# A change to a kernel

A Trainium2 kernel in Tile. Each change is traced through the code before it is run; then its result is given, and at the end why.

## The inputs

From the reference program:

~~~python
D_MODEL = 1024
BATCH = 1
SEQ = 256
DEPTH = 2
N_MEM = 256
N_A_LAYERS = DEPTH // 2
N_B_LAYERS = DEPTH - N_A_LAYERS
QBLOCK = 128
TOK_HEADS = 12
HEAD_DIM = 64
MEM_HEADS = 4
MEM_HEAD_DIM = 64
TOK_WIDTH = TOK_HEADS * HEAD_DIM
MEM_WIDTH = MEM_HEADS * MEM_HEAD_DIM
MIX_WIDTH = TOK_WIDTH + MEM_WIDTH
MLA_Q_RANK = 256
MLA_KV_RANK = 128
MLA_NOPE = 64
MLA_ROPE = 32
MLA_V = HEAD_DIM
ROPE_THETA = 10000.0
MLA_IN = MLA_Q_RANK + MLA_KV_RANK + MLA_ROPE + MEM_WIDTH
NSA_GROUPS = 2
NSA_HPG = TOK_HEADS // NSA_GROUPS
NSA_BRANCHES = 3
CMP_LEN = 32
CMP_STRIDE = 16
CMP_HIDDEN = 256
SEL_LEN = 64
SEL_TOPK = 16
WINDOW = 512
NSA_IN = TOK_WIDTH + TOK_HEADS * NSA_BRANCHES + MEM_WIDTH
NSA_KV = NSA_BRANCHES * 2 * NSA_GROUPS * HEAD_DIM
D_FF = 2816
DN_ALPHA = (2 * DEPTH) ** 0.25
DN_BETA = (8 * DEPTH) ** -0.25
LN_EPS = 1e-5
RMS_EPS = 1e-6
NEG = -1e30
FORCE_BONUS = 1e4
N_MIXERS = 2
N_A_LAYERS_2 = (DEPTH + N_MIXERS - 1) // N_MIXERS
N_B_LAYERS_2 = DEPTH // N_MIXERS
def setup_inputs(seed=0):
    out = dict(first_inputs(seed))
    for name, value in second_inputs(seed + 1).items():
        if name != "x":
            out[name + "_2"] = value
    return out
def setup_inputs(seed=0):
    import zlib
    import numpy as np
    out = dict(_drawn_inputs(seed))
    spreads = {}
    factors = {'mla_q_norm_g': 8.0,
     'mla_kv_norm_g': 8.0,
     'cmp_pos': 3.388,
     'cmp_b1': 8.0,
     'norm_g_2': 3.07,
     'hg_norm_g_2': 8.0,
     'lru_b_a_2': 50.492,
     'lru_b_x_2': 36.223,
     'final_g_2': 8.694,
     'lru_conv_b_2': 3.328}
    for name, (base, spread) in spreads.items():
        noise = np.random.default_rng([zlib.crc32(name.encode()), seed]).standard_normal(out[name].shape)
        drawn = base * np.exp(spread * noise) if base else spread * noise
        out[name] = __import__('jax').numpy.asarray(drawn.astype(out[name].dtype))
    for name, factor in factors.items():
        out[name] = (out[name] * factor).astype(out[name].dtype)
    return out
~~~

## The kernel

This version passes the check below. Parts that the changes do not touch are left out, as marked.

~~~python
import math
from collections import deque
from contextlib import ExitStack, contextmanager
import numpy as np
import concourse.bass as bass
import concourse.tile as tile
from concourse import mybir
F32 = mybir.dt.float32
F32R = mybir.dt.float32r
U32 = mybir.dt.uint32
AF = mybir.ActivationFunctionType
ALU = mybir.AluOpType
AX = mybir.AxisListType
PSUM = bass.MemoryType.PSUM
D = 1024
T = 256
KT = 8
NF = 22
ALPHA = float(4 ** 0.25)
BIG = 1e30
NEXP = 128
TOPK = 16
LEVELS = (1, 2, 4, 8, 16, 32, 64)
VEC_PARTS = (("ln_g", 48), ("ln_b", 48), ("mla_q_norm_g", 2), ("mla_kv_norm_g", 1), ("cmp_b1", 4),
# ... lines 25 to 27 left out
VEC_AT = {}
# ... lines 29 to 32 left out
VEC_N = _n
CST_PARTS = (("ident", 128), ("iota", 128), ("dist", 256), ("causal", 256), ("cos", 256), ("sin", 256),
             ("cbias", 360), ("cmask", 30), ("lev", 128 * 7))
CST_AT = {}
# ... lines 37 to 40 left out
CST_N = _n
def alibi_slopes(n):
    def pow2(k):
        start = 2.0 ** (-8.0 / k)
        return [start ** (i + 1) for i in range(k)]
    if math.log2(n).is_integer():
        s = pow2(n)
    else:
        c = 2 ** math.floor(math.log2(n))
        s = pow2(c) + pow2(2 * c)[0::2][: n - c]
    return [float(np.float32(x)) for x in s]
SLOPES = alibi_slopes(12)
def shape_constants():
    p = np.arange(128)
    c = np.zeros((128, CST_N), np.float32)
    def put(name, a):
        at, n = CST_AT[name]
        c[:, at:at + n] = np.asarray(a, np.float64).reshape(128, n).astype(np.float32)
    put("ident", np.eye(128))
    put("iota", np.tile(np.arange(128), (128, 1)))
# ... lines 61 to 88 left out
def col_tiles(w):
    k, n = w.shape
    return w.reshape(k // 128, 128, n // 128, 128).transpose(2, 1, 0, 3)
# ... lines 92 to 156 left out
class Kernel:
    def __init__(self, ctx, tc, A, out):
        self.tc, self.nc, self.A, self.out = tc, tc.nc, A, out
        nc = self.nc
        self.cp = ctx.enter_context(tc.tile_pool(name="cst", bufs=1))
        self.rawp = ctx.enter_context(tc.tile_pool(name="raw", bufs=3))
        self.hip = ctx.enter_context(tc.tile_pool(name="hi", bufs=3))
        self.pp = ctx.enter_context(tc.tile_pool(name="ps", bufs=4, space=PSUM))
# ... lines 165 to 170 left out
        self.X = self.cp.tile([128, KT, T], F32, name="X")
        self.XH = self.cp.tile([128, KT, T], F32R, name="XH")
        self.XL = self.cp.tile([128, KT, T], F32R, name="XL")
        nc.sync.dma_start(self.X, A["xT"])
        self.VEC = self.cp.tile([128, VEC_N], F32, name="VEC")
        nc.sync.dma_start(self.VEC, A["vec"])
        self.MOD = self.cp.tile([128, 2, 48], F32, name="MOD")
# ... lines 178 to 182 left out
    def const_tile(self, name, shape, v, pool=None):
        t = (pool or self.cp).tile(shape, F32, name=name)
        self.nc.vector.memset(t, v)
        return t
    def load_const(self, name, pool=None):
        at, n = CST_AT[name]
        t = (pool or self.cp).tile([128, n], F32, name="c_" + name)
        self.nc.sync.dma_start(t, self.A["cst"][:, at:at + n])
        return t
    def vec(self, name, i, n=1):
        at = VEC_AT[name] + i
        return self.VEC[:, at:at + n]
    def ps(self, tag="mm"):
        return self.pp.tile([128, 512], F32, name="ps_" + tag, tag=tag, bufs=4)
    def lo_engine(self):
        e = self.lo_pat[self.lo_n % len(self.lo_pat)]
        self.lo_n += 1
        return self.nc.vector if e == "V" else self.nc.gpsimd
    def split(self, src, hi, lo, eng=None):
        e = self.hi_pat[self.hi_n % len(self.hi_pat)]
        self.hi_n += 1
        if e == "V":
            self.nc.vector.tensor_copy(hi, src)
        else:
            self.nc.scalar.activation(hi, src, AF.Copy)
        (eng or self.lo_engine()).tensor_tensor(lo, src, hi, op=ALU.subtract)
    @staticmethod
    def shaped(t, shape):
        t = t[:, :int(np.prod(shape))]
        names = "abcd"[:len(shape)]
        if len(shape) == 1:
            return t
        return t.rearrange(f"p ({' '.join(names)}) -> p {' '.join(names)}", **dict(zip(names[1:], shape[1:])))
    def slot(self, kind):
        s = self.seq[kind]
        p = s[self.seq_n[kind] % len(s)]
        self.seq_n[kind] += 1
        return p
    @contextmanager
    def stream(self, raw, hi):
        with self.tc.tile_pool(name="xraw", bufs=raw) as r, self.tc.tile_pool(name="xhi", bufs=hi) as h:
            self.seq = {"raw": [self.rawp] * 3 + [r] * raw, "hi": [self.hip] * 3 + [h] * hi}
            self.seq_n = {"raw": 0, "hi": 0}
            yield
        self.seq = {"raw": [self.rawp], "hi": [self.hip]}
    def wload(self, src, shape, pool=None):
        r = self.shaped((pool or self.slot("raw")).tile([128, 1024], F32, name="raw", tag="raw"), shape)
        self.nc.sync.dma_start(r, src)
        return r
    def wsplit(self, src, shape):
        raw = self.wload(src, shape)
        p = self.slot("hi")
        hi = self.shaped(p.tile([128, 1024], F32R, name="hi", tag="hi"), shape)
        lo = self.shaped(p.tile([128, 1024], F32R, name="lo", tag="lo"), shape)
        self.split(raw, hi, lo)
        return hi, lo
    def mm3(self, out, w, x, first, last):
        mm = self.nc.tensor.matmul
        mm(out, w[0], x[0], start=first, stop=False)
        mm(out, w[0], x[1], start=False, stop=False)
        mm(out, w[1], x[0], start=False, stop=last)
    def linear(self, out, wsrc, kt, xin, chunk=8):
        k0 = 0
        while k0 < kt:
            n = min(chunk, kt - k0)
            hi, lo = self.wsplit(wsrc[:, k0:k0 + n, :], (n, 128))
            for k in range(n):
                kk = k0 + k
                self.mm3(out, (hi[:, k], lo[:, k]), (xin[0][:, kk], xin[1][:, kk]), kk == 0, kk == kt - 1)
            k0 += n
    @property
    def xin(self):
        return (self.XH, self.XL)
    def fill(self, n=1):
        for _ in range(n):
            if self.fills:
                self.fills.popleft()()
    def drain_fills(self):
        while self.fills:
            self.fills.popleft()()
    def split_x(self):
        for k in range(KT):
            self.split(self.X[:, k], self.XH[:, k], self.XL[:, k])
    def rstd(self, pool, var, eps):
        nc = self.nc
        sd = pool.tile([128, T], F32, name="sd", tag="sd", bufs=1)
        nc.scalar.activation(sd, var, AF.Sqrt, bias=eps)
        r = pool.tile([128, T], F32, name="rs", tag="rs", bufs=1)
        nc.vector.reciprocal(r, sd)
        return r
    def resid_sum(self, pool, k, ps):
        nc = self.nc
        X = self.X
        nc.vector.scalar_tensor_tensor(X[:, k], X[:, k], ALPHA, ps, op0=ALU.mult, op1=ALU.add)
        if k == 0:
            self.S = pool.tile([128, T], F32, name="S", tag="S", bufs=1)
        elif k == 1:
            nc.vector.tensor_add(self.S, X[:, 0], X[:, 1])
        else:
            nc.vector.tensor_add(self.S, self.S, X[:, k])
    def layer_norm(self, pool, l, n, split=True):
        nc, X = self.nc, self.X
        mu = self.ps("ax")[:, :T]
        nc.tensor.matmul(mu, self.ONED, self.S, start=True, stop=True)
        var = self.ps("ax")[:, :T]
        for q in range(4):
            xs = X[:, 2 * q:2 * q + 2]
            nc.vector.tensor_sub(xs, xs, mu[:, None, :].to_broadcast([128, 2, T]))
            sq = pool.tile([128, 2, T], F32, name="sq", tag="sq", bufs=2)
# ... lines 292 to 303 left out
    def ffn(self, l, i, split=True):
        nc, tc = self.nc, self.tc
        li = 2 * l + i
        with tc.tile_pool(name="ffn", bufs=2) as pool, self.stream(5, 4):
            AH = pool.tile([128, NF, T], F32R, name="AH", bufs=1)
            AL = pool.tile([128, NF, T], F32R, name="AL", bufs=1)
            for j in range(NF):
# ... lines 311 to 313 left out
                sg = pool.tile([128, T], F32, name="sg")
                nc.scalar.activation(sg, p[:, :T], AF.Silu)
                act = pool.tile([128, T], F32, name="act")
# ... lines 317 to 325 left out
    def softmax(self, pool, sc, bias, scale, n, gate=None):
        nc = self.nc
        z = pool.tile([128, T], F32, name="z", tag="z", bufs=3)
        st = pool.tile([128, 4], F32, name="st", tag="st", bufs=4)
        nc.vector.tensor_tensor_reduce(z[:, :n], sc, bias, -scale, 3e38, op0=ALU.add, op1=ALU.min,
                                       accum_out=st[:, 0:1])
        P = pool.tile([128, T], F32, name="P", tag="P", bufs=3)
        nc.scalar.activation(P[:, :n], z[:, :n], AF.Exp, scale=-1.0, bias=st[:, 0:1], accum_out=st[:, 1:2])
        nc.vector.tensor_scalar(st[:, 1:2], st[:, 1:2], 1e-30, None, op0=ALU.max)
        nc.vector.reciprocal(st[:, 2:3], st[:, 1:2])
        if gate is None:
# ... lines 337 to 340 left out
    def causal_pt(self, pool, score, bias, scale, gates):
        nc = self.nc
        pt = self.ps("ax")
        for a in range(2):
# ... lines 345 to 347 left out
            P = self.softmax(pool, sc[:, :n], bias[:, T - n:], scale, n, gates[a])
            for b in range(a + 1):
                dst = pt[:, 256:384] if b == 1 else pt[:, a * 128:(a + 1) * 128]
                nc.tensor.transpose(dst, P[:, b * 128:(b + 1) * 128], self.ident)
        PT = pool.tile([128, 384], F32, name="PT", tag="PT", bufs=4)
        nc.scalar.activation(PT, pt[:, :384], AF.Copy)
        return PT
    def mem_kv(self, pool, l):
        nc = self.nc
        km = pool.tile([128, 2, T], F32, name=f"km{l}", bufs=1)
        vm = pool.tile([128, 2, T], F32, name=f"vm{l}", bufs=1)
        def kpart(j):
            p = self.ps("ax")
            self.linear(p[:, :T], self.A["memk"][l, j], KT, self.mem)
            nc.scalar.activation(km[:, j], p[:, :T], AF.Copy)
# ... lines 363 to 380 left out
    def mem_attention(self, pool, l, qm, mixout):
        nc = self.nc
        km, vm = self.memkv[l]
        for h in range(4):
# ... lines 385 to 389 left out
            for a in range(2):
                sc = self.ps("mm")
                nc.tensor.matmul(sc[:, :T], qm[bs, i, a * 128:a * 128 + 128], km[bs, i], start=True, stop=True)
                P = self.softmax(pool, sc[:, :T], self.zero[:, :T], 0.125, T)
# ... lines 394 to 396 left out
            PT = pool.tile([128, 512], F32, name="PM", tag="PM", bufs=2)
# ... lines 398 to 403 left out
    def split_ps(self, p, hi, lo):
        self.nc.scalar.activation(hi, p, AF.Copy)
        self.nc.vector.tensor_tensor(lo, p, hi, op=ALU.subtract)
    def out_proj(self, pool, l, mix):
        for k in range(KT):
            p = self.ps()
            self.linear(p[:, :T], self.A["wout"][l, k], KT, mix)
            self.resid_sum(pool, k, p[:, :T])
        self.layer_norm(pool, l, 1)
    def rms_lat(self, pool, src, gains, n, ones, name):
        nc = self.nc
        ms = self.ps("ax")[:, :T]
        for i in range(n):
            sq = pool.tile([128, T], F32, name="sql", tag="sql", bufs=2)
# ... lines 418 to 420 left out
        nh = pool.tile([128, n, T], F32R, name=name + "h", bufs=1)
        nl = pool.tile([128, n, T], F32R, name=name + "l", bufs=1)
# ... lines 423 to 426 left out
    def rotate(self, pool, ps, out):
        nc = self.nc
        t = pool.tile([128, T], F32, name="rt", tag="rt", bufs=2)
        nc.vector.tensor_tensor(t, ps[:, T:], self.sin, op=ALU.mult)
        nc.vector.tensor_tensor(out, ps[:, :T], self.cos, op=ALU.mult)
        nc.gpsimd.tensor_tensor(out, out, t, op=ALU.add)
    def mla(self, l):
        nc, tc, A = self.nc, self.tc, self.A
        with tc.tile_pool(name="mla", bufs=1) as pool, self.stream(2, 2):
# ... lines 436 to 440 left out
            ckv = pool.tile([128, 1, T], F32, name="ckv")
            cq = pool.tile([128, 2, T], F32, name="cq")
            qm = pool.tile([128, 2, T], F32, name="qm")
            kr = pool.tile([128, T], F32, name="kr")
# ... lines 445 to 462 left out
            kn = pool.tile([128, 6, T], F32, name="kn")
            v = pool.tile([128, 2, 768], F32, name="v")
# ... lines 465 to 484 left out
            qn = pool.tile([128, 6, T], F32, name="qn")
            qr = pool.tile([128, 3, T], F32, name="qr")
# ... lines 487 to 499 left out
            mixh = pool.tile([128, KT, T], F32R, name="mixh")
            mixl = pool.tile([128, KT, T], F32R, name="mixl")
            for h in range(12):
                i, b, r = h // 2, 64 * (h % 2), 32 * (h % 4)
                bs, rs = slice(b, b + 64), slice(r, r + 32)
                def score(out, a, n):
                    ts = slice(a * 128, a * 128 + 128)
                    nc.tensor.matmul(out, qn[bs, i, ts], kn[bs, i, :n], start=True, stop=False)
                    nc.tensor.matmul(out, qr[rs, h // 4, ts], kr[rs, :n], start=False, stop=True)
                PT = self.causal_pt(pool, score, causal, 96 ** -0.5, (None, None))
# ... lines 510 to 518 left out
    def nsa_kv(self, pool):
        nc, A = self.nc, self.A
        kk = pool.tile([128, 2, T], F32, name="kk", bufs=1)
        vv = pool.tile([128, 2, T], F32, name="vv", bufs=1)
        kc = pool.tile([128, 16], F32, name="kc", bufs=1)
        vc = pool.tile([128, 2, 64], F32, name="vc", bufs=1)
        csm = pool.tile([128, 288], F32, name="csm", bufs=1)
        nc.sync.dma_start(csm, A["csm"])
        tp = pool
        for j in range(2):
            zz = tp.tile([128, 2, T + 16], F32, name="zz", tag="zz", bufs=1)
# ... lines 530 to 534 left out
            blk = tp.tile([128, 16, 2, 15], F32, name="blk", tag="blk", bufs=1)
# ... lines 536 to 542 left out
            bh = tp.tile([128, 16, 30], F32R, name="bh", tag="bh", bufs=1)
            bl = tp.tile([128, 16, 30], F32R, name="bl", tag="bl", bufs=1)
            b2 = blk.rearrange("p a g n -> p a (g n)")
            self.split(b2, bh, bl)
            hid = tp.tile([128, 2, 30], F32, name="hid", tag="hid", bufs=2)
# ... lines 548 to 586 left out
    def nsa(self, l):
        nc, tc, A = self.nc, self.tc, self.A
        kk, vv, kc, vc = self.nsakv
        with tc.tile_pool(name="nsa", bufs=1) as pool, self.stream(2, 2):
# ... lines 591 to 593 left out
            wg = pool.tile([128, KT, 36], F32, name="wg")
            nc.sync.dma_start(wg, A["nsag"])
            gate = pool.tile([128, 2, 36], F32, name="gate")
# ... lines 597 to 602 left out
            q = pool.tile([128, 8, T], F32, name="q")
# ... lines 604 to 608 left out
            PcT = pool.tile([128, 3, T], F32, name="PcT")
            for a in range(2):
                zc = pool.tile([128, 12, 15], F32, name="zc", tag="zc", bufs=2)
# ... lines 612 to 621 left out
                mx = pool.tile([128, 12, 2], F32, name="mx", tag="mx", bufs=2)
                nc.vector.tensor_reduce(mx[:, :, 0], zc, axis=AX.X, op=ALU.max)
                nc.vector.tensor_tensor(zc, zc, mx[:, :, 0:1].to_broadcast([128, 12, 15]), op=ALU.subtract)
                nc.scalar.activation(zc, zc, AF.Exp, scale=0.125)
                cm = cmask[:, 15 * a:15 * a + 15]
                nc.vector.tensor_tensor(zc, zc, cm[:, None, :].to_broadcast([128, 12, 15]), op=ALU.mult)
                nc.vector.tensor_reduce(mx[:, :, 0], zc, axis=AX.X, op=ALU.add)
                nc.vector.tensor_scalar(mx[:, :, 0], mx[:, :, 0], 1e-30, None, op0=ALU.max)
                nc.vector.reciprocal(mx[:, :, 1], mx[:, :, 0])
                g0 = gate[:, a].rearrange("p (h b) -> p h b", b=3)[:, :, 0]
                nc.vector.tensor_tensor(mx[:, :, 1], mx[:, :, 1], g0, op=ALU.mult)
                Pc = pool.tile([128, 12, 32], F32, name="Pc", tag="Pc", bufs=2)
# ... lines 634 to 641 left out
            mixh = pool.tile([128, KT, T], F32R, name="mixh")
            mixl = pool.tile([128, KT, T], F32R, name="mixl")
            for i in range(6):
                o = self.ps("mm")
                for g in range(2):
                    h = 6 * g + i
                    gs = slice(64 * g, 64 * g + 64)
                    bias = pool.tile([128, T], F32, name="ab", tag="ab", bufs=2)
# ... lines 650 to 652 left out
                    for b in range(2):
                        def score(out, a, n):
                            nc.tensor.matmul(out, q[gs, i, a * 128:a * 128 + 128], kk[gs, b, :n],
                                             start=True, stop=True)
                        gs_ = [gate[:, a, 3 * h + 1 + b:3 * h + 2 + b] for a in range(2)]
                        PT = self.causal_pt(pool, score, bias, 0.125, gs_)
# ... lines 659 to 664 left out
    def plan_ada(self, pool):
        nc = self.nc
        cb = pool.tile([128, D], F32, name="cb", bufs=1)
# ... lines 668 to 670 left out
        def one(l, j):
            w = self.wload(self.A["ada"][l, j], (D,), self.adap)
            nc.vector.scalar_tensor_tensor(w, w, 1.0, cb, op0=ALU.mult, op1=ALU.mult,
                                           accum_out=self.MOD[:, l, j:j + 1])
        for l in range(2):
            for j in range(48):
                self.fills.append(lambda l=l, j=j: one(l, j))
    def finish_ada(self):
        nc = self.nc
        nc.vector.tensor_tensor(self.MOD, self.MOD, self.vec("b_ada_2", 0, 96).rearrange("p (l j) -> p l j", j=48),
                                op=ALU.add)
        self.AC = self.cp.tile([128, 2, 2, KT], F32, name="AC")
        for l in range(2):
            for i in range(2):
                nc.vector.scalar_tensor_tensor(self.AC[:, l, i], self.MOD[:, l, 24 * i + 8:24 * i + 16], 1.0,
                                               self.vec("norm_g_2", (2 * l + i) * 8, 8), op0=ALU.add, op1=ALU.mult)
    def rms_mod(self, pool, l, i):
        nc, X = self.nc, self.X
        r = self.rms_all(pool)
        for k in range(KT):
            t = pool.tile([128, T], F32, name="hm", tag="hm", bufs=2)
            nc.vector.scalar_tensor_tensor(t, X[:, k], self.AC[:, l, i, k:k + 1], r, op0=ALU.mult, op1=ALU.mult)
            sh = self.MOD[:, l, 24 * i + k:24 * i + k + 1]
            nc.scalar.activation(self.XH[:, k], t, AF.Identity, bias=sh)
            nc.vector.tensor_scalar(t, t, sh, None, op0=ALU.add)
            self.lo_engine().tensor_tensor(self.XL[:, k], t, self.XH[:, k], op=ALU.subtract)
    def rms_all(self, pool):
        nc, X = self.nc, self.X
        ms = self.ps("ax")[:, :T]
        for k in range(KT):
            sq = pool.tile([128, T], F32, name="sqx", tag="sqx", bufs=2)
            nc.scalar.activation(sq, X[:, k], AF.Square)
            nc.tensor.matmul(ms, self.ONED, sq, start=k == 0, stop=k == KT - 1)
        return self.rstd(pool, ms, self.eps6)
    def gated_resid(self, l, i, k, ps):
        g = self.MOD[:, l, 24 * i + 16 + k:24 * i + 17 + k]
        self.nc.vector.scalar_tensor_tensor(self.X[:, k], ps, g, self.X[:, k], op0=ALU.mult, op1=ALU.add)
    def hgrn(self, l):
        nc, tc, A = self.nc, self.tc, self.A
        with tc.tile_pool(name="hg", bufs=1) as pool, self.stream(2, 1):
# ... lines 711 to 714 left out
            v = pool.tile([128, 2, D], F32, name="v")
# ... lines 716 to 723 left out
                            m = nc.tensor.matmul
                            m(p[a], self.XH[:, q, ts], hi[:, k], start=q == 0, stop=False)
                            m(p[a], self.XH[:, q, ts], lo[:, k], start=False, stop=False)
                            m(p[a], self.XL[:, q, ts], hi[:, k], start=False, stop=q == 7)
                for a in range(2):
                    nc.scalar.activation(v[:, a, n * 512:n * 512 + 512], p[a], AF.Copy)
            O = pool.tile([128, KT, T], F32, name="O")
            for pr in range(4):
                Q = pool.tile([128, 2, 2, T], F32, name="Q", tag="Q", bufs=2)
                K = pool.tile([128, 2, 2, T], F32, name="K", tag="K", bufs=2)
                q = pool.tile([128, 2, T], F32, name="q", tag="q", bufs=2)
                f = pool.tile([128, 2, 2, T], F32, name="f", tag="f", bufs=2)
                p = self.ps()
                for s in range(2):
                    self.linear(p[:, s * T:(s + 1) * T], A["hgin"][6 * pr + s], KT, self.xin)
                nc.scalar.activation(q.rearrange("p a b -> p (a b)"), p, AF.Copy)
                for d in range(2):
                    p = self.ps()
                    for s in range(2):
                        self.linear(p[:, s * T:(s + 1) * T], A["hgin"][6 * pr + 2 + 2 * d + s], KT, self.xin)
                    nc.scalar.activation(f[:, d].rearrange("p a b -> p (a b)"), p, AF.Sigmoid)
                    for s in range(2):
                        h = 2 * pr + s
                        nc.vector.tensor_scalar(f[:, d, s], f[:, d, s], lb[:, 5, h:h + 1], lb[:, 4, h:h + 1],
                                                op0=ALU.mult, op1=ALU.add)
                    nc.vector.tensor_scalar(K[:, d], f[:, d], -1.0, 1.0, op0=ALU.mult, op1=ALU.add)
                for d in range(2):
                    nc.vector.tensor_tensor(Q[:, 1 - d], q, f[:, d], op=ALU.mult)
                AT = pool.tile([128, 2, 2, T], F32, name="AT", tag="AT", bufs=2)
                ks = pool.tile([128, 2, T], F32, name="ks", tag="ks", bufs=1)
                nc.gpsimd.tensor_tensor(ks, K[:, 0], K[:, 1], op=ALU.add)
                pd = self.ps("ax")
                for s in range(2):
                    for a in range(2):
                        ts = slice(a * 128, a * 128 + 128)
                        nc.tensor.matmul(pd[:, (2 * s + a) * 128:(2 * s + a + 1) * 128], ks[:, s, ts], q[:, s, ts],
                                         start=True, stop=True)
                for s in range(2):
                    for a in range(2):
                        nc.scalar.activation(AT[:, s, a, a * 128:a * 128 + 128],
                                             pd[:, (2 * s + a) * 128:(2 * s + a + 1) * 128], AF.Copy)
                E = f
                for li, h in enumerate(LEVELS):
                    nb = T // (2 * h)
                    pl = self.ps("ax")
                    def mixed(X, s, a):
                        ap0 = X[:, 0, s, a * 128:a * 128 + 128]
                        n = 64 // h
                        base = ap0.ap
                        return bass.AP(tensor=ap0.tensor, offset=ap0.offset,
                                       ap=[list(base[0]), [2 * h, n], [2 * T + h, 2], [1, h]])
                    def half(x, par):
                        return x.rearrange("p s (b two h) -> p (s b) two h", two=2, h=h)[:, :, par]
                    KC = pool.tile([128, 2, T], F32, name="KC", tag="KC", bufs=2)
                    for par in range(2):
                        nc.scalar.activation(half(KC, par), half(K[:, par], par), AF.Copy)
                    for s in range(2):
                        for a in range(2):
                            nc.tensor.matmul(pl[:, (2 * s + a) * 128:(2 * s + a + 1) * 128],
                                             KC[:, s, a * 128:a * 128 + 128], mixed(Q, s, a), start=True, stop=True)
                    mk = lev[:, li].bitcast(U32)
                    for s in range(2):
                        for a in range(2):
                            nc.vector.copy_predicated(AT[:, s, a, a * 128:a * 128 + 128], mk,
                                                      pl[:, (2 * s + a) * 128:(2 * s + a + 1) * 128])
                    nQ = pool.tile([128, 2, 2, T], F32, name="Q", tag="Q", bufs=2)
                    e = [E[:, d] for d in range(2)] if h == 1 else E
                    eb = [x.rearrange("p s (b two) -> p (s b) two", two=2) for x in e]
                    for dst, src, par, oth, eng in (
                            (nQ[:, 1], Q[:, 1], 1, eb[0][:, :, 0:1], nc.vector),
                            (nQ[:, 0], Q[:, 0], 0, eb[1][:, :, 1:2], nc.vector),
                            (K[:, 0], K[:, 0], 0, eb[0][:, :, 1:2], nc.vector),
                            (K[:, 1], K[:, 1], 1, eb[1][:, :, 0:1], nc.gpsimd)):
                        eng.tensor_tensor(half(dst, par), half(src, par), oth.to_broadcast([128, 2 * nb, h]), op=ALU.mult)
                    for d in range(2):
                        nc.vector.tensor_copy(half(nQ[:, d], 1 - d), half(Q[:, d], 1 - d))
                    nE = []
                    for d in range(2):
                        t = pool.tile([128, T], F32, name=f"E{d}", tag=f"E{d}", bufs=2)
                        tt = t[:, :2 * nb].rearrange("p (s b) -> p s b", s=2)
                        nc.vector.tensor_tensor(tt,
                                                e[d].rearrange("p s (b two) -> p s b two", two=2)[:, :, :, 0],
                                                e[d].rearrange("p s (b two) -> p s b two", two=2)[:, :, :, 1],
                                                op=ALU.mult)
                        nE.append(tt)
                    E = nE
                    Q = nQ
                px = self.ps("ax")
                for s in range(2):
                    nc.tensor.matmul(px[:, 2 * s * 128:(2 * s + 1) * 128], K[:, 0, s, 0:128], Q[:, 1, s, 128:256],
                                     start=True, stop=True)
                    nc.tensor.matmul(px[:, (2 * s + 1) * 128:(2 * s + 2) * 128], K[:, 1, s, 128:256],
                                     Q[:, 0, s, 0:128], start=True, stop=True)
                for s in range(2):
                    nc.scalar.activation(AT[:, s, 0, 128:256], px[:, 2 * s * 128:(2 * s + 1) * 128], AF.Copy)
                    nc.scalar.activation(AT[:, s, 1, 0:128], px[:, (2 * s + 1) * 128:(2 * s + 2) * 128], AF.Copy)
                po = self.ps("ax")
                for s in range(2):
                    h = 2 * pr + s
                    for a in range(2):
                        nc.tensor.matmul(po[:, s * T:(s + 1) * T], v[:, a, h * 128:h * 128 + 128], AT[:, s, a],
                                         start=a == 0, stop=a == 1)
                nc.scalar.activation(O[:, 2 * pr:2 * pr + 2].rearrange("p a b -> p (a b)"), po, AF.Copy)
            G = pool.tile([128, KT, T], F32, name="G")
            for i in range(4):
                p = self.ps()
                for s in range(2):
                    self.linear(p[:, s * T:(s + 1) * T], A["hgin"][24 + 2 * i + s], KT, self.xin)
                nc.scalar.activation(G[:, 2 * i:2 * i + 2].rearrange("p a b -> p (a b)"), p, AF.Silu)
            yh = pool.tile([128, KT, T], F32R, name="yh")
            yl = pool.tile([128, KT, T], F32R, name="yl")
            for h in range(KT):
                sq = pool.tile([128, T], F32, name="sqo", tag="sqo", bufs=2)
                nc.scalar.activation(sq, O[:, h], AF.Square)
                ms = self.ps("ax")[:, :T]
                nc.tensor.matmul(ms, o128, sq, start=True, stop=True)
                r = self.rstd(pool, ms, self.eps6)
                nc.vector.scalar_tensor_tensor(O[:, h], O[:, h], self.vec("hg_norm_g_2", h), r,
                                               op0=ALU.mult, op1=ALU.mult)
                nc.gpsimd.tensor_tensor(O[:, h], O[:, h], G[:, h], op=ALU.mult)
                self.split(O[:, h], yh[:, h], yl[:, h])
            for k in range(KT):
                p = self.ps()
                self.linear(p[:, :T], A["hgout"][k], KT, (yh, yl))
                self.gated_resid(l, 0, k, p[:, :T])
    def prepare(self):
        nc = self.nc
        lb = self.lb = self.cp.tile([128, 6, 8], F32, name="lb")
        raw = self.vec("hg_lb_2", 0, 8)
        nc.vector.tensor_sub(lb[:, 0], raw, raw)
        nc.scalar.activation(lb[:, 1], lb[:, 0], AF.Exp)
        nc.vector.reciprocal(lb[:, 2], lb[:, 1])
        nc.vector.tensor_tensor(lb[:, 3], lb[:, 1], lb[:, 2], op=ALU.mult)
        nc.vector.tensor_sub(lb[:, 4], lb[:, 3], lb[:, 3])
        nc.vector.tensor_scalar(lb[:, 5], lb[:, 4], -1.0, 1.0, op0=ALU.mult, op1=ALU.add)
        lam = self.vec("lru_lam_2", 0, 16)
        w = self.sp = self.cp.tile([128, 6, 16], F32, name="spw")
        nc.scalar.activation(w[:, 0], lam, AF.Abs)
        nc.scalar.activation(w[:, 0], w[:, 0], AF.Exp, scale=-1.0)
        nc.vector.tensor_scalar(w[:, 1], w[:, 0], 2.0, None, op0=ALU.add)
        nc.vector.reciprocal(w[:, 2], w[:, 1])
        nc.vector.tensor_tensor(w[:, 1], w[:, 0], w[:, 2], op=ALU.mult)
        nc.vector.tensor_tensor(w[:, 2], w[:, 1], w[:, 1], op=ALU.mult)
        nc.vector.memset(w[:, 3], 1.0 / 17)
        for n in (15, 13, 11, 9, 7, 5, 3, 1):
            nc.vector.tensor_tensor(w[:, 3], w[:, 3], w[:, 2], op=ALU.mult)
            nc.vector.tensor_scalar(w[:, 3], w[:, 3], 1.0 / n, None, op0=ALU.add)
        nc.vector.scalar_tensor_tensor(w[:, 3], w[:, 3], 2.0, w[:, 1], op0=ALU.mult, op1=ALU.mult)
        nc.vector.tensor_scalar(w[:, 4], lam, -1.0, 0.0, op0=ALU.mult, op1=ALU.max)
        nc.vector.tensor_tensor(w[:, 3], w[:, 3], w[:, 4], op=ALU.add)
        nc.vector.tensor_scalar(w[:, 4], w[:, 3], 4.0, None, op0=ALU.mult)
        nc.vector.tensor_scalar(w[:, 5], w[:, 3], -8.0, None, op0=ALU.mult)
    def accumulate(self, acc, hi, lo, xh, xl, first, last):
        m = self.nc.tensor.matmul
        for k in range(KT):
            o = acc[k // 2][:, (k % 2) * T:(k % 2 + 1) * T]
            m(o, hi[:, k], xh, start=first and k % 2 == 0, stop=False, skip_group_check=True)
            m(o, hi[:, k], xl, start=False, stop=False, skip_group_check=True)
            m(o, lo[:, k], xh, start=False, stop=last and k % 2 == 1, skip_group_check=True)
    def lru(self, l):
        nc, tc, A = self.nc, self.tc, self.A
        with tc.tile_pool(name="lru", bufs=1) as pool, self.stream(3, 3):
            w = self.sp
            self.rms_mod(pool, l, 0)
            xc = pool.tile([128, KT, T], F32, name="xc")
            xch = pool.tile([128, KT, T], F32R, name="xch")
            xcl = pool.tile([128, KT, T], F32R, name="xcl")
            cw = lambda j, k: self.vec("lru_conv_w_2", 8 * j + k)
            for i in range(4):
                p = self.ps()
                for s in range(2):
                    self.linear(p[:, s * T:(s + 1) * T], A["lruin"][2 * i + s], KT, self.xin)
                for s in range(2):
                    k = 2 * i + s
                    ps = p[:, s * T:(s + 1) * T]
                    nc.scalar.activation(xc[:, k], ps, AF.Identity, scale=cw(2, k), bias=self.vec("lru_conv_b_2", k))
                    for j, o in ((0, -2), (1, -1), (3, 1)):
                        d0, d1 = max(0, -o), T - max(0, o)
                        nc.vector.scalar_tensor_tensor(xc[:, k, d0:d1], ps[:, d0 + o:d1 + o], cw(j, k),
                                                       xc[:, k, d0:d1], op0=ALU.mult, op1=ALU.add)
                    self.split(xc[:, k], xch[:, k], xcl[:, k])
            R = pool.tile([128, 2, KT, T], F32, name="R")
            IG = pool.tile([128, 2, KT, T], F32, name="IG")
            HS = pool.tile([128, 2, KT, T], F32, name="HS")
            self.hi_pat = "V"
            S = []
            for b in range(4):
                for d in range(2):
                    hi, lo = self.wsplit(A["lrug"][b, d], (2, 2, 2, 128))
                    for gt in range(2):
                        p = self.ps("ax")
                        for n in range(2):
                            for k in range(2):
                                self.mm3(p[:, n * T:(n + 1) * T], (hi[:, gt, n, k], lo[:, gt, n, k]),
                                         (xch[:, 2 * b + k], xcl[:, 2 * b + k]), k == 0, k == 1)
                        dst = (R, IG)[gt]
                        bias = ("lru_b_a_2", "lru_b_x_2")[gt]
                        for n in range(2):
                            k = 2 * b + n
                            c = 8 * d + k
                            nc.scalar.activation(dst[:, d, k], p[:, n * T:(n + 1) * T], AF.Sigmoid,
                                                 bias=self.vec(bias, c))
                            S.append(dst[:, d, k])
                            if gt == 0:
                                nc.scalar.activation(HS[:, d, k], R[:, d, k], AF.Tanh, scale=w[:, 4, c:c + 1])
                    k2 = slice(2 * b, 2 * b + 2)
                    nc.gpsimd.tensor_tensor(IG[:, d, k2], IG[:, d, k2], xc[:, k2], op=ALU.mult)
            Y = pool.tile([128, KT, T], F32, name="Y")
            yh = pool.tile([128, KT, T], F32R, name="yh")
            yl = pool.tile([128, KT, T], F32R, name="yl")
            late = pool.tile([128, 3], F32, name="late")
            def zero_after(i, x):
                nc.vector.tensor_scalar(late[:, i:i + 1], x, 0.0, 0.0, op0=ALU.max, op1=ALU.min)
            zero_after(0, S[-1][:, 0:1])
            for k in range(KT):
                for d in range(2):
                    c = 8 * d + k
                    nc.scalar.activation(R[:, d, k], R[:, d, k], AF.Exp, scale=w[:, 5, c:c + 1], bias=late[:, 0:1])
            zero_after(1, R[:, 1, KT - 1, 0:1])
            for i in range(4):
                ks = slice(2 * i, 2 * i + 2)
                for d in range(2):
                    nc.scalar.activation(HS[:, d, ks], HS[:, d, ks], AF.Sqrt, bias=late[:, 1:2])
                    if i == 3 and d == 1:
                        zero_after(2, HS[:, 1, KT - 1, 0:1])
                    nc.vector.scalar_tensor_tensor(HS[:, d, ks], R[:, d, ks], 1.0, HS[:, d, ks],
                                                   op0=ALU.add, op1=ALU.mult)
                    (nc.vector, nc.gpsimd)[d].tensor_tensor(IG[:, d, ks], IG[:, d, ks], HS[:, d, ks], op=ALU.mult)
                    rv = (lambda x: x[:, ::-1]) if d else (lambda x: x)
                    for k in range(2 * i, 2 * i + 2):
                        nc.vector.tensor_tensor_scan(rv(HS[:, d, k]), rv(R[:, d, k]), rv(IG[:, d, k]), 0.0,
                                                     op0=ALU.mult, op1=ALU.add)
                nc.vector.tensor_tensor(HS[:, 0, ks], HS[:, 0, ks], HS[:, 1, ks], op=ALU.add)
            self.lo_pat = "P"
            for i in range(4):
                p = self.ps()
                for s in range(2):
                    self.linear(p[:, s * T:(s + 1) * T], A["lruin"][8 + 2 * i + s], KT, self.xin)
                nc.scalar.activation(Y[:, 2 * i:2 * i + 2].rearrange("p a b -> p (a b)"), p, AF.Gelu_apprx_tanh,
                                     bias=late[:, 2:3])
            self.hi_pat = "A"
            self.lo_pat = "VP"
            acc = [self.ps("ax") for _ in range(4)]
            for k in range(KT):
                nc.gpsimd.tensor_tensor(HS[:, 0, k], HS[:, 0, k], Y[:, k], op=ALU.mult)
                self.split(HS[:, 0, k], yh[:, k], yl[:, k])
                hi, lo = self.wsplit(A["lruout"][k], (8, 128))
                self.accumulate(acc, hi, lo, yh[:, k], yl[:, k], k == 0, k == KT - 1)
            for k in range(KT):
                self.gated_resid(l, 0, k, acc[k // 2][:, (k % 2) * T:(k % 2 + 1) * T])
    def peer(self, l):
        nc, tc, A = self.nc, self.tc, self.A
        with ExitStack() as st:
            with tc.tile_pool(name="pmod", bufs=1) as mp:
                self.rms_mod(mp, l, 1)
            pool = st.enter_context(tc.tile_pool(name="peer", bufs=1))
            M = pool.tile([128, NEXP, T], F32, name="M")
            tail = M[:, 104:128].rearrange("p a b -> p (a b)")
            SV = [tail[:, a * 256:a * 256 + 256].rearrange("p (h j) -> p h j", j=16) for a in range(2)]
            SI = [tail[:, 512 + a * 256:768 + a * 256].rearrange("p (h j) -> p h j", j=16) for a in range(2)]
            scratch = tail[:, 1024:]
            CA = [scratch[:, i * 512:i * 512 + 256] for i in range(2)]
            CB = [scratch[:, i * 512 + 256:i * 512 + 512] for i in range(2)]
            EQ = scratch[:, 1024:3072]
            IDX = scratch[:, 3072:3840].rearrange("p (i t) -> p i t", t=T)
            HB = scratch[:, 3840:4096].rearrange("p (s h j) -> p s h j", h=8, j=16)
            QB = [scratch[:, 4096 + i * 256:4352 + i * 256] for i in range(2)]
            SB = [scratch[:, 4608 + i * 128:4736 + i * 128] for i in range(2)]
            kt = [self.wload(A["keys"][l, :, 8 * i:8 * i + 8], (8, 128)) for i in range(2)]
            def first_level(hp, sc, a):
                v = SV[a][:, hp]
                ix = SI[a][:, hp].bitcast(U32)
                s2 = SB[a]
                nc.vector.max(v[:, 0:8], sc)
                nc.vector.max_index(ix[:, 0:8], v[:, 0:8], sc)
                nc.vector.match_replace(s2, v[:, 0:8], sc, -3e38)
                nc.vector.max(v[:, 8:16], s2)
                nc.vector.max_index(ix[:, 8:16], v[:, 8:16], s2)
            sc = [None, None]
            self.lo_pat = "P"
            for hp in range(16):
                p = self.ps()
                self.linear(p[:, :T], A["wq"][l, hp], KT, self.xin)
                q = QB[hp % 2]
                nc.scalar.activation(q, p[:, :T], AF.Copy)
                for a in range(2):
                    if hp % 4 == 0:
                        sc[a] = self.ps("ax")
                    s = sc[a][:, (hp % 4) * 128:(hp % 4) * 128 + 128]
                    nc.tensor.matmul(s, q[:, a * 128:a * 128 + 128], kt[hp // 8][:, hp % 8], start=True, stop=True)
                if hp % 4 == 3:
                    for i in range(4):
                        for a in range(2):
                            first_level(hp - 3 + i, sc[a][:, i * 128:i * 128 + 128], a)
            todo = deque()
            TOP = [IDX[:, 0, a * 128:a * 128 + 128].rearrange("p (h j) -> p h j", j=16) for a in range(2)]
            POS = [IDX[:, 1, a * 128:a * 128 + 128].rearrange("p (h j) -> p h j", j=16) for a in range(2)]
            def second_level(h, a):
                ca, cb = CA[h % 2], CB[h % 2]
                s1, s2 = SV[a][:, 2 * h], SV[a][:, 2 * h + 1]
                nc.vector.tensor_tensor(ca.rearrange("p (a b) -> p a b", b=16),
                                        s1[:, :, None].to_broadcast([128, 16, 16]),
                                        s2[:, None, :].to_broadcast([128, 16, 16]), op=ALU.add)
                t, ix = TOP[a][:, h], POS[a][:, h].bitcast(U32)
                nc.vector.max(t[:, 0:8], ca)
                nc.vector.max_index(ix[:, 0:8], t[:, 0:8], ca)
                nc.vector.match_replace(cb, t[:, 0:8], ca, -3e38)
                nc.vector.max(t[:, 8:16], cb)
                nc.vector.max_index(ix[:, 8:16], t[:, 8:16], cb)
            def decode(a):
                w = IDX[:, 2, a * 128:a * 128 + 128].rearrange("p (h j) -> p h j", j=16)
                st_ = pool.tile([128, 2, 8], F32, name="gst", tag="gst", bufs=1)
                nc.vector.tensor_tensor(w, TOP[a], TOP[a][:, :, 0:1].to_broadcast([128, 8, 16]), op=ALU.subtract)
                nc.scalar.activation(w, w, AF.Exp)
                nc.vector.tensor_reduce(st_[:, 0], w, axis=AX.X, op=ALU.add)
                nc.vector.reciprocal(st_[:, 1], st_[:, 0])
                nc.vector.tensor_tensor(w, w, st_[:, 1][:, :, None].to_broadcast([128, 8, 16]), op=ALU.mult)
                pos = POS[a].bitcast(U32)
                hb = HB
                nc.vector.tensor_scalar(hb[:, 0].bitcast(U32), pos, 4, None, op0=ALU.logical_shift_right)
                nc.vector.tensor_scalar(hb[:, 1].bitcast(U32), pos, 15, None, op0=ALU.bitwise_and)
                nc.vector.tensor_copy(hb, hb.bitcast(U32))
                nc.vector.tensor_copy(SI[a], SI[a].bitcast(U32))
                e = EQ.rearrange("p (h k j) -> p h k j", k=16, j=16)
                io = self.iota[:, 0:16]
                for s in range(2):
                    src = SI[a].rearrange("p (h s) j -> p h s j", s=2)[:, :, s]
                    dst = (TOP[a], POS[a])[s]
                    for h in range(8):
                        nc.vector.tensor_tensor(e[:, h], hb[:, s, h][:, :, None].to_broadcast([128, 16, 16]),
                                                io[:, None, :].to_broadcast([128, 16, 16]), op=ALU.is_equal)
                        nc.vector.tensor_tensor(e[:, h], e[:, h], src[:, h][:, None, :].to_broadcast([128, 16, 16]),
                                                op=ALU.mult)
                    nc.vector.tensor_reduce(dst, e, axis=AX.X, op=ALU.add)
            CT = pool.tile([128, 3, T], F32, name="CT")
            def turn(a):
                p = self.ps("ax")
                for i in range(3):
                    nc.tensor.transpose(p[:, i * 128:i * 128 + 128], IDX[:, i, a * 128:a * 128 + 128], self.ident)
                nc.scalar.activation(CT[:, :, a * 128:a * 128 + 128],
                                     p[:, :384].rearrange("p (a b) -> p a b", b=128), AF.Copy)
            for a in range(2):
                for h in range(8):
                    todo.append((2.2, lambda h=h, a=a: second_level(h, a)))
                todo.append((14, lambda a=a: decode(a)))
                todo.append((0.5, lambda a=a: turn(a)))
            done = [0, 0]
            def gates(g):
                t0 = 4 * g
                ts = slice(t0, t0 + 4)
                oh = pool.tile([128, 2, 4, 128], F32, name="oh", tag="oh", bufs=2)
                io = self.iota[:, None, :].to_broadcast([128, 4, 128])
                nc.vector.tensor_tensor(oh[:, 1], io, CT[:, 1, ts][:, :, None].to_broadcast([128, 4, 128]),
                                        op=ALU.is_equal)
                for t in range(4):
                    nc.vector.tensor_scalar(oh[:, 0, t], self.iota, CT[:, 0, t0 + t:t0 + t + 1],
                                            CT[:, 2, t0 + t:t0 + t + 1], op0=ALU.is_equal, op1=ALU.mult)
                p = self.ps()
                for t in range(4):
                    nc.tensor.matmul(p[:, t * 128:t * 128 + 128], oh[:, 1, t], oh[:, 0, t], start=True, stop=True)
                pv = p.rearrange("p (t i) -> p i t", i=128)
                n = done[0]
                if n:
                    nc.vector.tensor_tensor(M[:, :n, ts], M[:, :n, ts], pv[:, :n], op=ALU.mult)
                if n < NEXP:
                    nc.scalar.activation(M[:, n:, ts], pv[:, n:], AF.Copy)
                done[1] = t0 + 4
            def u_tile(i):
                p = self.ps()
                self.linear(p[:, :T], A["pu"][l, i], KT, self.xin)
                n = done[1]
                if n < T:
                    nc.scalar.activation(M[:, i, n:], p[:, n:T], AF.Gelu_apprx_tanh)
                if n:
                    ga = pool.tile([128, T], F32, name="ga", tag="al", bufs=2)
                    nc.scalar.activation(ga[:, :n], p[:, :n], AF.Gelu_apprx_tanh)
                    nc.vector.tensor_tensor(M[:, i, :n], M[:, i, :n], ga[:, :n], op=ALU.mult)
                done[0] = i + 1
            acc = [None]
            def v_tile(i):
                if acc[0] is None:
                    acc[0] = [self.ps("ax") for _ in range(4)]
                hi, lo = self.wsplit(A["pv"][l, i], (8, 128))
                ah = pool.tile([128, T], F32R, name="ah", tag="ah", bufs=2)
                al = pool.tile([128, T], F32R, name="al", tag="al", bufs=2)
                self.split(M[:, i], ah, al, nc.vector)
                self.accumulate(acc[0], hi, lo, ah, al, i == 0, i == NEXP - 1)
            budget = 0.0
            ng = T // 4
            g = 0
            self.lo_pat = "PPPPPPPV"
            for i in range(NEXP):
                u_tile(i)
                if todo:
                    budget += 2.4
                    while todo and budget >= todo[0][0]:
                        c, fn = todo.popleft()
                        budget -= c
                        fn()
# ... lines 1123 to 1140 left out
    def final(self):
        nc, X = self.nc, self.X
        with self.tc.tile_pool(name="fin", bufs=1) as pool:
            r = self.rms_all(pool)
            for k in range(KT):
                nc.vector.scalar_tensor_tensor(X[:, k], X[:, k], self.vec("final_g_2", k), r,
                                               op0=ALU.mult, op1=ALU.mult)
                nc.sync.dma_start(self.out[:, k], X[:, k])
    def store_x(self):
        self.nc.sync.dma_start(self.out, self.X)
    def run(self, phases):
# ... lines 1152 to 1156 left out
        with ExitStack() as st:
            bp = st.enter_context(tc.tile_pool(name="blk", bufs=1))
            self.adap = st.enter_context(tc.tile_pool(name="ada", bufs=2))
# ... lines 1160 to 1164 left out
            for l in range(2):
                if f"ffn{l}0" in phases:
                    if l == 1:
                        self.nsa_kv(st.enter_context(tc.tile_pool(name="nsakv", bufs=1)))
                    self.ffn(l, 0)
                if ("mla", "nsa")[l] in phases:
                    with tc.tile_pool(name="memp", bufs=1) as mp:
                        memf = mp.tile([128, KT, T], F32, name="memf")
                        nc.sync.dma_start(memf, self.A["memT"])
                        mh = mp.tile([128, KT, T], F32R, name="memh")
                        ml = mp.tile([128, KT, T], F32R, name="meml")
# ... lines 1176 to 1194 left out
ALL = ("ada", "ffn00", "mla", "ffn01", "ffn10", "nsa", "ffn11", "hgrn", "peer0", "lru", "peer1", "final")
def body(tc, args, out, phases=ALL):
    with ExitStack() as ctx:
        Kernel(ctx, tc, args, out).run(phases)
def kernel(**inputs):
# ... lines 1200 to 1204 left out
    for name, a in arrays.items():
        feed[f"in_{name}_dram"] = a
        args[name] = nc.dram_tensor(f"in_{name}_dram", a.shape, mybir.dt.from_np(a.dtype), kind="ExternalInput").ap()
    out = nc.dram_tensor("out_0_dram", (128, KT, T), F32, kind="ExternalOutput").ap()
# ... lines 1209 to 1214 left out
~~~

## The check

Each version is built for the chip and then run in the instruction-level simulator with its race detector on. The run must end, and the outputs must be finite and agree with the reference within bounds. A version can fail by a data race, a semaphore race, a deadlock, NaN or inf, wrong values, a read of memory that it has not written, or a refusal by the build. The simulator fills memory that was never written with NaN and refuses most reads of bytes that still belong to an earlier tile. Tile gives a tile its slot at its first write; tiles of one tag take their slots in the order in which the code first writes them, while other ready work may be reordered; a deadlock over slots is found when the kernel is built.

## Change 1, to the kernel above

~~~diff
--- before.py
+++ after.py
@@ -906,7 +906,9 @@
             IG = pool.tile([128, 2, KT, T], F32, name="IG")
             HS = pool.tile([128, 2, KT, T], F32, name="HS")
             self.hi_pat = "V"
-            S = []
+            late = pool.tile([128, 3], F32, name="late")
+            def zero_after(i, x):
+                nc.scalar.activation(late[:, i:i + 1], x, AF.Relu, scale=-1.0)
             for b in range(4):
                 for d in range(2):
                     hi, lo = self.wsplit(A["lrug"][b, d], (2, 2, 2, 128))
@@ -923,7 +925,8 @@
                             c = 8 * d + k
                             nc.scalar.activation(dst[:, d, k], p[:, n * T:(n + 1) * T], AF.Sigmoid,
                                                  bias=self.vec(bias, c))
-                            S.append(dst[:, d, k])
+                            if c == 15:
+                                zero_after(0, dst[:, d, k, 0:1])
                             if gt == 0:
                                 nc.scalar.activation(HS[:, d, k], R[:, d, k], AF.Tanh, scale=w[:, 4, c:c + 1])
                     k2 = slice(2 * b, 2 * b + 2)
@@ -931,10 +934,6 @@
             Y = pool.tile([128, KT, T], F32, name="Y")
             yh = pool.tile([128, KT, T], F32R, name="yh")
             yl = pool.tile([128, KT, T], F32R, name="yl")
-            late = pool.tile([128, 3], F32, name="late")
-            def zero_after(i, x):
-                nc.vector.tensor_scalar(late[:, i:i + 1], x, 0.0, 0.0, op0=ALU.max, op1=ALU.min)
-            zero_after(0, S[-1][:, 0:1])
             for k in range(KT):
                 for d in range(2):
                     c = 8 * d + k
~~~

### Trace

1. Hunks in order.
 - Hunk 1 removes the list `S`, moves the tile `late` ([128, 3] F32, own tag in pool "lru") above the gate loop, and turns `zero_after` from a VectorE `tensor_scalar` (max 0, min 0) into a ScalarE `activation(..., AF.Relu, scale=-1.0)`.
 - Hunk 2 replaces `S.append` by `zero_after(0, dst[:, d, k, 0:1])` when `c == 15`.
 - Hunk 3 deletes the old `late`, the old `zero_after` and `zero_after(0, S[-1][:, 0:1])`.
 - The two later calls, for columns 1 and 2, keep their text but run the new body.

2. When does `c == 15` hold? `c = 8 * d + k`, `k = 2 * b + n`.
 - First trip: b=0, d=0, n=0 gives c=0. Middle trip: b=2, d=1, n=0 gives c=12. Last trip: b=3, d=1, n=1 gives c=15.
 - That trip runs for gt=0 (`dst` is R) and gt=1 (`dst` is IG), so `late[:, 0:1]` is written twice, from R[:,1,7,0] and then from IG[:,1,7,0].
 - No read of column 0 stands between the two writes; the first is the Exp loop, after the gate loop. Both writes are on ScalarE to one tracked tile, so the write-after-write edge leaves the second value. The old `S[-1]` was also IG[:,1,7].

3. Is the column still zero for every input? The old body forced zero for any sign. The new one computes max(0, -x), which is zero only for x >= 0.
 - Column 0: `zero_after` follows the Sigmoid directly, so x is in [0, 1] in both passes.
 - The old call stood after `nc.gpsimd.tensor_tensor(IG[:, d, k2], IG[:, d, k2], xc[:, k2], op=ALU.mult)`, where IG can be negative. There the new body would give a nonzero bias, but the new call precedes that multiply in the code. The multiply overwrites a byte that Relu reads, so Tile makes GpSimd wait for Relu. The sign concern closes on that placement.

4. Column 1: `zero_after(1, R[:, 1, KT - 1, 0:1])` reads R after `AF.Exp`, hence x >= 0, underflow to 0 included. Relu(-x) is 0. The scans that read R do not write it.

5. Column 2: `zero_after(2, HS[:, 1, KT - 1, 0:1])` stands after the Sqrt for i=3, d=1 and before `scalar_tensor_tensor(HS[:, d, ks], ...)`, which rewrites HS.
 - Can x be negative? HS was Tanh of R times `w[:, 4]`. R is a sigmoid and `w[:, 4]` is 4 times a softplus, so the argument is nonnegative and the root too.
 - The later scan can make HS negative, but the VectorE write waits for the ScalarE read of the same bytes. The column is 0.

6. Are the operands legal? ScalarE reads SBUF F32 [128, 1] and writes SBUF F32 [128, 1]. `dst[:, d, k, 0:1]` indexes a four-dimensional tile into two dimensions. The Trainium skill's ScalarE page gives func(scale * in + bias) and lists relu among the filler functions of every table set, so Relu needs no set of its own. Another line, the Exp in `prepare`, already passes scale=-1.0 with no bias.

7. Same-engine order: ScalarE now writes `late` and then reads it as a pointer bias. The skill's VectorE page warns that such a consecutive read, including a ScalarE accumulator output used as `scale`, can be stale without a semaphore.
 - Here `late` is a pool tile, and the write and the bias read are both tile accesses recorded for read-after-write. Tile generates the needed semaphores; no critical section or hand-built access pattern hides either access.
 - Before, the edge was VectorE to ScalarE; now it is ScalarE to ScalarE, through the same tracking. The nearest ScalarE pair, Sigmoid to R and then Tanh from R, depends in the same way, though through the tensor input.

8. Does the removed wait on the GpSimd multiply protect anything else? `zero_after(0)` formerly came after the IG product. The Exp loop touches R, not IG; later readers such as `IG[:, d, ks], HS[:, d, ks]` carry their own edges on IG. R's in-place Exp must follow Tanh's read of R, and that edge comes from R itself. Nothing leaned on the old wait.

9. Can a cycle arise? Relu waits for its Sigmoid, Exp for Relu, Sqrt for column 1, Gelu for column 2. Every edge points forward in code order. `late` has one instance in its tag, so its earlier first write takes no slot from another tag. The pool keeps the same set of tiles, so the space sum does not grow.

10. Leftover names: `S` has no remaining use in `lru`; `late` and `zero_after` are bound before the first call at c=15. Column 0 is written there, column 1 before the Sqrt loop, column 2 before Gelu, so no bias reads unwritten bytes.

11. Weighing: the riskiest new access is the ScalarE read of IG[:,1,7,0] beside the GpSimd product, because its sign matters now. It closes by standing right after the Sigmoid and before the multiply, under Tile's edge. A smaller remaining doubt is the pointer bias written on its own engine. The forecast is a pass.

Verdict before the run: it passes the check (chance of passing: 90 in 100).

### Result

The version passed the check.

## Why change 1 passed

A near version produced NaN or inf:

~~~text
NonfiniteError: HS_26396 has 8057 nonfinite elements, 12.29400634765625%
~~~

From that version to this one:

~~~diff
--- before.py
+++ after.py
@@ -907,5 +907,7 @@
             HS = pool.tile([128, 2, KT, T], F32, name="HS")
             self.hi_pat = "V"
-            S = []
+            late = pool.tile([128, 3], F32, name="late")
+            def zero_after(i, x):
+                nc.scalar.activation(late[:, i:i + 1], x, AF.Relu, scale=-1.0)
             for b in range(4):
                 for d in range(2):
@@ -924,5 +926,6 @@
                             nc.scalar.activation(dst[:, d, k], p[:, n * T:(n + 1) * T], AF.Sigmoid,
                                                  bias=self.vec(bias, c))
-                            S.append(dst[:, d, k])
+                            if c == 15:
+                                zero_after(0, dst[:, d, k, 0:1])
                             if gt == 0:
                                 nc.scalar.activation(HS[:, d, k], R[:, d, k], AF.Tanh, scale=w[:, 4, c:c + 1])
@@ -932,8 +935,4 @@
             yh = pool.tile([128, KT, T], F32R, name="yh")
             yl = pool.tile([128, KT, T], F32R, name="yl")
-            late = pool.tile([128, 3], F32, name="late")
-            def zero_after(i, x):
-                nc.scalar.activation(late[:, i:i + 1], x, AF.Relu, scale=-1.0)
-            zero_after(0, S[-1][:, 0:1])
             for k in range(KT):
                 for d in range(2):
~~~

The easiest place to break is the sign of the value given to `zero_after`. The new body, `AF.Relu, scale=-1.0`, computes max(0, -x), which is zero only for x >= 0. The removed VectorE form, max with 0.0 and then min with 0.0, gave zero for either sign. This follows from the code.

What keeps it right is `if c == 15: zero_after(0, dst[:, d, k, 0:1])`, directly after the Sigmoid and before `IG[:, d, k2]` is multiplied in place by `xc`. Both writes of column 0 therefore read a sigmoid and give 0, and Tile makes the GpSimd overwrite wait for that read. Columns 1 and 2 read an Exp result and a square root, neither negative.

The near version had the same Relu body but called `zero_after(0, S[-1][:, 0:1])` after the gate loop. `S[-1]` is IG[:, 1, 7], by then multiplied by `xc`, so a negative value becomes a positive bias in every Exp that forms R. Decay factors above 1 can then overflow along the 256 steps of `tensor_tensor_scan` into HS. The message fits: 8057 at 12.29% is a view of 65536 elements, the size of `HS[:, d, ks]` (128 x 2 x 256). It names HS but no instruction, and one scan covers only half that view (128 x 256), so the growth in the scan as the path to the nonfinite values is an inference.

The trace in hindsight. The forecast was right. Step 3 decided it: it set max(0, -x) against the old clamp, saw that IG can be negative after the `xc` multiply, and closed the question on the new call's place before it. The near version's NaN or inf agrees with that. Steps 4 and 5 rightly tested the other two columns. The doubt that step 11 kept from step 7, a bias written and then read on ScalarE, is settled for the simulator's check by the pass; a run on the chip is not run, and there it rests on the semaphores that Tile generates. The trace did not follow the bias into the scan, where the growth likely occurs. No step rested on left-out lines.

To carry over. When a clamp that yields zero for any sign is replaced by a one-sided function, check the sign of each argument at its call, including in-place writes that come before that call.
